# Interleaved row order for the first 256 contraction rows of b, with a matching column order for a

A Trainium2 kernel in Tile, reviewed for correctness before it was run.

## The reference

~~~python
import numpy as np
def setup_inputs():
    m, k, n = 2048, 2048, 2048
    return {
        "a": np.random.randn(m, k).astype(np.float32),
        "b": np.random.randn(k, n).astype(np.float32),
        "gamma": np.random.randn(n).astype(np.float32),
        "eps": np.float32(1e-5),
    }
def reference(a: np.ndarray, b: np.ndarray, gamma: np.ndarray, eps: np.float32) -> np.ndarray:
    x = np.matmul(a, b)
    rms = np.sqrt(np.mean(x ** 2, axis=-1, keepdims=True) + eps)
    return (gamma * x / rms).astype(np.float32)
import numpy as _np_drawn
_drawn = setup_inputs
def setup_inputs():
    _np_drawn.random.seed(86419146)
    return _drawn()
~~~

## The kernel before

This version passed the check below.

~~~python
from contextlib import ExitStack
import concourse.bass as bass
import concourse.tile as tile
from concourse import bass_utils, mybir
from concourse._compat import with_exitstack
from concourse.masks import make_identity
FP32 = mybir.dt.float32
BF16 = mybir.dt.bfloat16
FP16 = mybir.dt.float16
I32 = mybir.dt.int32
ACTF = mybir.ActivationFunctionType
ALU = mybir.AluOpType
@with_exitstack
def kernel_body(
    ctx: ExitStack,
    tc: tile.TileContext,
    a: bass.AP,
    b: bass.AP,
    gamma: bass.AP,
    eps: float,
    out: bass.AP,
):
    nc = tc.nc
    P = 128
    M, K = a.shape
    _, N = b.shape
    KT = K // P
    KP = KT // 2
    W2 = 2 * P
    MB = M // P
    CH = 512
    NCH = N // CH
    HALF = N // 2
    HB = 4
    NG = MB // 2
    G0 = HB // 2
    ctx.enter_context(tc.manual_schedule())
    consts = ctx.enter_context(tc.tile_pool(name="consts", bufs=1))
    a_pool = ctx.enter_context(tc.tile_pool(name="a_pool", bufs=2))
    sq_pool = ctx.enter_context(tc.tile_pool(name="sq_pool", bufs=1))
    stat_pool = ctx.enter_context(tc.tile_pool(name="stat_pool", bufs=4))
    msq_pool = ctx.enter_context(tc.tile_pool(name="msq_pool", bufs=8))
    ps_t = ctx.enter_context(tc.tile_pool(name="ps_t", bufs=1, space=bass.MemoryType.PSUM))
    ps_a = ctx.enter_context(tc.tile_pool(name="ps_a", bufs=7, space=bass.MemoryType.PSUM))
    inv_sqrt_n = 1.0 / float(N) ** 0.5
    early = consts.tile([P, 6 * 2048], BF16, name="early")
    head_at = consts.tile([P, KT, HB, P], BF16, name="head_at")
    raw = [[consts.tile([P, 2, HALF], BF16, name=f"b_{j}_{kp}") for kp in range(KP)]
           for j in range(2)]
    t_left = consts.tile([P, 3, KP, CH], BF16, name="t_left")
    t_right = early.rearrange("p (s k n) -> p s k n", s=3, k=KP)
    sums = [t_left, t_right]
    a0f = early[:, 0:2048].bitcast(FP32).rearrange("p (r k) -> p r k", r=HB)
    b0f = [early[:, 2048 + t * 2048:2048 + (t + 1) * 2048].bitcast(FP32) for t in range(2)]
    NAH = 6
    ah_slot = [early[:, 6144 + s * 1024:6144 + (s + 1) * 1024].rearrange("p (r k) -> p r k", r=HB)
               for s in range(NAH)]
    at_even = consts.tile([P, 2, KT, P], FP16, name="at_even")
    at_odd = (head_at.rearrange("p t r m -> p (t r m)").bitcast(FP16)
              [:, 0:2 * K].rearrange("p (b t m) -> p b t m", b=2, t=KT))
    x_slot = [consts.tile([P, HALF], FP32, name=f"x_{n}") for n in range(8)]
    spare = head_at.rearrange("p t r m -> p (t r m)")[:, K:2 * K].bitcast(FP32)
    spare = [spare[:, 0:CH], consts.tile([P, CH], FP32, name="t_first")]
    def a16_slot(mb):
        flat = head_at.rearrange("p t r m -> p (t r m)").bitcast(FP16)
        return flat[:, (2 + mb % 2) * K:(3 + mb % 2) * K]
    s_sum = {s: consts.tile([P, KP, P], FP16, name=f"s_{s}") for s in (1, 2, 5, 6, 7)}
    def at(mb):
        return (at_even, at_odd)[(mb // 2) % 2][:, mb % 2]
    nc.sync.dma_start(out=a0f, in_=a[0:HB * P, 0:W2].rearrange("(r p) k -> p r k", p=P))
    for t in range(2):
        nc.scalar.dma_start(out=b0f[t], in_=b[t * P:(t + 1) * P, 0:HALF])
    def ah(kp):
        return ah_slot[(kp - 1) % NAH]
    def load_b(j, kp):
        nc.gpsimd.dma_start(
            out=raw[j][kp],
            in_=b[kp * W2:(kp + 1) * W2, j * HALF:(j + 1) * HALF].rearrange(
                "(t p) n -> p t n", p=P))
    def load_head(kp):
        nc.gpsimd.dma_start(
            out=ah(kp),
            in_=a[0:HB * P, kp * W2:(kp + 1) * W2].rearrange("(r p) k -> p r k", p=P))
        load_b(0, kp)
    a32 = {}
    def load_half(mb, h):
        if h == 0:
            a32[mb] = a_pool.tile([P, K], FP32, name="a32")
        nc.gpsimd.dma_start(out=a32[mb][:, h * HALF:(h + 1) * HALF],
                            in_=a[mb * P:(mb + 1) * P, h * HALF:(h + 1) * HALF])
    def load_block(mb):
        a32[mb] = a_pool.tile([P, K], FP32, name="a32")
        nc.gpsimd.dma_start(out=a32[mb], in_=a[mb * P:(mb + 1) * P, :])
    pace = consts.tile([P, 1], FP32, name="pace")
    def wait_for(src):
        nc.gpsimd.tensor_copy(out=pace, in_=src)
    load_head(1)
    identity_f = t_left[:, 2, KP - 1, 0:2 * P].bitcast(FP32)
    make_identity(nc, identity_f)
    for kp in range(2, 4):
        load_head(kp)
    warm = sq_pool.tile([P, 2 * CH], BF16, name="sq")
    nc.vector.memset(warm, 0.0)
    nc.vector.memset(pace, 1.0)
    nc.scalar.activation(out=pace, in_=pace, func=ACTF.Sqrt)
    identity = consts.tile([P, P], BF16, name="identity")
    nc.vector.tensor_copy(out=identity, in_=identity_f)
    identity_h = consts.tile([P, P], FP16, name="identity_h")
    nc.vector.tensor_copy(out=identity_h, in_=identity_f)
    warm_bank = ps_a.tile([P, CH], FP32, name="acc")
    for _ in range(11):
        nc.tensor.matmul(warm_bank, warm[:, 0:P], warm[:, 0:CH], start=True, stop=True)
    gamma_sb = consts.tile([P, N], FP32, name="gamma_sb")
    def transpose_first():
        bank = [ps_t.tile([P, CH], FP32, name="tbank"), ps_a.tile([P, CH], FP32, name="acc")]
        view = [b.rearrange("p (r m) -> p r m", r=HB) for b in bank]
        for t in range(2):
            for r in range(HB):
                nc.tensor.matmul(view[t][:, r, :], a0f[:, r, t * P:(t + 1) * P], identity_f,
                                 is_transpose=True, start=(r == 0), stop=(r == HB - 1))
        for t in range(2):
            cast_first = [lambda: nc.vector.tensor_copy(out=raw[0][0][:, t, :CH],
                                                        in_=b0f[t][:, :CH]),
                          lambda: nc.scalar.copy(out=raw[0][0][:, t, CH:], in_=b0f[t][:, CH:])]
            move = [lambda h=h: nc.vector.tensor_copy(
                out=head_at[:, t, 2 * h:2 * h + 2, :], in_=view[t][:, 2 * h:2 * h + 2, :])
                for h in range(2)]
            for work in (cast_first + move if t == 0 else move + cast_first):
                work()
    def transpose_head(kp):
        bank = ps_t.tile([P, CH], FP32, name="tbank")
        view = bank.bitcast(BF16).rearrange("p (t r m) -> p t r m", t=2, r=HB)
        for t in range(2):
            for r in range(HB):
                nc.tensor.matmul(
                    view[:, t, r, :], ah(kp)[:, r, t * P:(t + 1) * P], identity,
                    is_transpose=True,
                    start=(t == 0 and r == 0), stop=(t == 1 and r == HB - 1),
                )
        nc.vector.tensor_copy(out=head_at[:, 2 * kp:2 * kp + 2, :, :], in_=view)
    a16 = {}
    def transpose_half(mb, g, own_bank):
        if own_bank:
            bank = ps_t.tile([P, CH], FP32, name="tbank")
        else:
            bank = ps_a.tile([P, CH], FP32, name="acc")
        view = bank.bitcast(FP16).rearrange("p (g m) -> p g m", m=P)
        for n in range(8):
            kt = g * 8 + n
            nc.tensor.matmul(
                view[:, n, :], a16[mb][:, kt * P:(kt + 1) * P], identity_h,
                is_transpose=True, start=(n == 0), stop=(n == 7),
            )
        return view
    def take_transposed(mb, g, view, copy):
        copy(out=at(mb)[:, g * 8:(g + 1) * 8, :], in_=view)
    def transpose_dma(mb):
        nc.sync.dma_start_transpose(at(mb), a16[mb])
    msq = {}
    n_sq = {}
    def new_msq(mb):
        msq[mb] = msq_pool.tile([P, NCH + 1], FP32, name="msq")
        n_sq[mb] = 0
    for mb in range(HB):
        new_msq(mb)
        nc.gpsimd.memset(msq[mb][:, NCH - 1:NCH], 0.0)
        nc.gpsimd.memset(msq[mb][:, NCH:], float(eps))
    norm = {}
    factor = {}
    def row_norm(mb):
        n2 = stat_pool.tile([P, 2], FP32, name="n2")
        for h in range(2):
            junk = sq_pool.tile([P, 2 * CH], BF16, name="sq")
            nc.scalar.activation(out=junk, in_=a32[mb][:, h * HALF:(h + 1) * HALF],
                                 func=ACTF.Square, scale=2.0 ** -8, accum_out=n2[:, h:h + 1])
        norm[mb] = stat_pool.tile([P, 1], FP32, name="norm")
        nc.scalar.activation(out=norm[mb], in_=n2[:, 0:1], func=ACTF.Sqrt, bias=n2[:, 1:2],
                             scale=1.0)
    def row_factor(mb):
        s = stat_pool.tile([P, 1], FP32, name="s")
        nc.vector.tensor_scalar_max(out=s, in0=norm.pop(mb), scalar1=1e-18)
        nc.vector.reciprocal(out=s, in_=s)
        nc.vector.tensor_single_scalar(out=s.bitcast(I32), in_=s.bitcast(I32),
                                       scalar=0x7F800000, op=ALU.bitwise_and)
        new_msq(mb)
        nc.vector.tensor_scalar(out=msq[mb][:, NCH:], in0=s, scalar1=s, scalar2=float(eps),
                                op0=ALU.mult, op1=ALU.mult)
        factor[mb] = s
    def row_apply(mb):
        a16[mb] = a16_slot(mb)
        if mb < HB + 2:
            nc.vector.tensor_scalar_mul(out=a16[mb], in0=a32.pop(mb), scalar1=factor.pop(mb))
        else:
            nc.scalar.activation(out=a16[mb], in_=a32.pop(mb), func=ACTF.Copy,
                                 scale=factor.pop(mb))
    def quarter(g, r, c):
        if g < G0:
            return head_at[:, c::2, 2 * g + r, :]
        return at(2 * g + r)[:, c::2, :]
    def sum_of(g, s):
        return s_sum[s].bitcast(BF16) if g < G0 else s_sum[s]
    def a_sums(g, which, lo=0, hi=KP):
        a11, a12, a21, a22 = (quarter(g, r, c) for r in range(2) for c in range(2))
        terms = {1: (a11, a22, ALU.add), 2: (a21, a22, ALU.add), 5: (a11, a12, ALU.add),
                 6: (a21, a11, ALU.subtract), 7: (a12, a22, ALU.subtract)}
        for s in which:
            x, y, op = terms[s]
            nc.vector.tensor_tensor(out=sum_of(g, s)[:, lo:hi, :], in0=x[:, lo:hi, :],
                                    in1=y[:, lo:hi, :], op=op)
    def b_quarter(j, kp, r, c):
        return raw[j][kp][:, r, c * CH:(c + 1) * CH]
    def b_sums(j, kp):
        b11, b12, b21, b22 = (b_quarter(j, kp, r, c) for r in range(2) for c in range(2))
        for n, (x, y, op) in enumerate(((b11, b22, ALU.add), (b12, b22, ALU.subtract),
                                        (b21, b11, ALU.subtract))):
            nc.vector.tensor_tensor(out=sums[j][:, n, kp, :], in0=x, in1=y, op=op)
    def b_sums_in_place(j, kp):
        flat = raw[j][kp].rearrange("p t n -> p (t n)").rearrange("p (q n) -> p q n", q=4)
        nc.vector.tensor_tensor(out=flat[:, 1:3, :], in0=flat[:, 1:3, :], in1=flat[:, 0::3, :],
                                op=ALU.add)
    def product_matmul(g, j, m, bank, kp, start=True):
        lhsT = {3: quarter(g, 0, 0), 4: quarter(g, 1, 1)}[m] if m in (3, 4) else sum_of(g, m)
        rhs = {1: lambda: sums[j][:, 0, kp, :], 2: lambda: b_quarter(j, kp, 0, 0),
               3: lambda: sums[j][:, 1, kp, :], 4: lambda: sums[j][:, 2, kp, :],
               5: lambda: b_quarter(j, kp, 1, 1), 6: lambda: b_quarter(j, kp, 0, 1),
               7: lambda: b_quarter(j, kp, 1, 0)}[m]()
        nc.tensor.matmul(bank, lhsT[:, kp, :], rhs,
                         start=(start and kp == 0), stop=(kp == KP - 1),
                         skip_group_check=not start)
    def product(g, j, m, bank, start=True, within={}):
        for kp in range(KP):
            for work in within.get(kp, ()):
                work()
            product_matmul(g, j, m, bank, kp, start)
    x_half = {}
    n_x = [0]
    def square(mb, src):
        c = n_sq[mb]
        n_sq[mb] += 1
        sq = sq_pool.tile([P, 2 * CH], BF16, name="sq")
        nc.scalar.activation(out=sq[:, 0:CH], in_=src, func=ACTF.Square,
                             scale=inv_sqrt_n, accum_out=msq[mb][:, c:c + 1])
    def square_half(mb, h):
        c = n_sq[mb]
        n_sq[mb] += 1
        sq = sq_pool.tile([P, 2 * CH], BF16, name="sq")
        nc.scalar.activation(out=sq, in_=x_tile(mb, h), func=ACTF.Square,
                             scale=inv_sqrt_n, accum_out=msq[mb][:, c:c + 1])
    def x_tile(mb, h):
        if (mb, h) not in x_half:
            n = n_x[0]
            n_x[0] += 1
            if n < 8:
                slot = n
            else:
                g = n // 4
                slot = ((0, 4, 1, 5), (0, 1, 4, 5))[g // 2 % 2 == 0][n % 4] + 2 * (g % 2)
            x_half[mb, h] = x_slot[slot]
        return x_half[mb, h]
    def x_chunk(mb, c):
        return x_tile(mb, c // 2)[:, (c % 2) * CH:(c % 2 + 1) * CH]
    rms_of = {}
    def take_rms(mb):
        tot = stat_pool.tile([P, 1], FP32, name="tot")
        nc.vector.reduce_sum(out=tot, in_=msq.pop(mb), axis=mybir.AxisListType.X)
        rms_of[mb] = stat_pool.tile([P, 1], FP32, name="rms")
        nc.scalar.activation(out=rms_of[mb], in_=tot, func=ACTF.Sqrt)
    def inverse(rms):
        r = stat_pool.tile([P, 1], FP32, name="r")
        nc.vector.reciprocal(out=r, in_=rms)
        return r
    def inverse_rms(last, partial):
        rms = stat_pool.tile([P, 1], FP32, name="rms")
        nc.scalar.activation(out=rms, in_=last, func=ACTF.Sqrt, bias=partial, scale=1.0)
        return inverse(rms)
    def rows(mb, lo, hi):
        return out[mb * P:(mb + 1) * P, lo:hi]
    inverse_of = {}
    def scale(mb, order=(0, 1)):
        if mb not in inverse_of:
            if mb not in rms_of:
                take_rms(mb)
            inverse_of[mb] = inverse(rms_of.pop(mb))
        for h in order:
            x = x_half[mb, h]
            nc.vector.scalar_tensor_tensor(
                out=x, in0=x, scalar=inverse_of[mb], in1=gamma_sb[:, h * HALF:(h + 1) * HALF],
                op0=ALU.mult, op1=ALU.mult)
    def store(mb, order=(0, 1)):
        for h in order:
            nc.sync.dma_start(out=rows(mb, h * HALF, (h + 1) * HALF), in_=x_half.pop((mb, h)))
    def finish(mb, order=(0, 1)):
        for h in order:
            scale(mb, (h,))
            store(mb, (h,))
    def head_rhs(c, kt):
        return raw[c // 2][kt // 2][:, kt % 2, (c % 2) * CH:(c % 2 + 1) * CH]
    def head_matmul(bank, r, c, kt):
        nc.tensor.matmul(bank, head_at[:, kt, r, :], head_rhs(c, kt),
                         start=(kt == 0), stop=(kt == KT - 1))
    def new_bank():
        return ps_a.tile([P, CH], FP32, name="acc")
    later = [("b", kp) for kp in range(KP)] + [("a", n) for n in range(4)]
    def load_later(n):
        for _ in range(min(n, len(later))):
            kind, which = later.pop(0)
            load_b(1, which) if kind == "b" else load_half(HB + which // 2, which % 2)
    def stream(groups, kp, before=(), when=None):
        order = [(g, kt) for kt in (2 * kp, 2 * kp + 1) for g in groups]
        if kp == KP - 1 or (kp == 0 and not before):
            order.sort(key=lambda x: groups.index(x[0]))
        for n, (g, kt) in enumerate(order):
            if n == (when or len(groups)):
                for work in before:
                    work()
            if kt == 0:
                banks[g] = new_bank()
            head_matmul(banks[g], *g, kt)
    def stream_in_parts(g, kp):
        part = ps_t.tile([P, CH], FP32, name="tbank")
        for t in range(2):
            nc.tensor.matmul(part, head_at[:, 2 * kp + t, g[0], :], head_rhs(g[1], 2 * kp + t),
                             start=(t == 0), stop=(t == 1))
        x = x_chunk(*g)
        if kp == 0:
            nc.scalar.copy(out=x, in_=part)
        else:
            nc.vector.tensor_tensor(out=x, in0=part, in1=x, op=ALU.add)
    def evict(groups, on_vector):
        for n, g in enumerate(groups):
            copy = nc.vector.tensor_copy if n in on_vector else nc.scalar.copy
            copy(out=x_chunk(*g), in_=banks[g])
    PAIR = G0 - 1
    groups1 = [(r, c) for r in range(HB) for c in range(2)][:-1]
    last1 = (HB - 1, 1)
    banks = {}
    for r in range(HB):
        x_tile(r, 0)
    early_sums = {4: ((2,), 0, 6), 5: ((5,), 0, 7), 6: ((1,), 0, KP)}
    transpose_first()
    for kp in range(KP):
        if kp + 4 < KP:
            load_head(kp + 4)
        else:
            load_later(1)
        before = [lambda: transpose_head(kp + 1)] if kp + 1 < KP else []
        if kp in early_sums:
            before.append(lambda: a_sums(PAIR, *early_sums[kp]))
        stream(groups1, kp, before, len(groups1) + 5 if kp == 0 else None)
        if kp == KP - 1:
            evict(groups1, (1, 3, 5))
        stream_in_parts(last1, kp)
        if kp > 0:
            b_sums(0, kp - 1)
        if 0 < kp < KP - 2:
            b_sums_in_place(0, kp - 1)
    load_later(2)
    squares = groups1 + [last1]
    plain = [(r, c) for r in range(2) for c in (2, 3)]
    pair = {}
    def pair_matmul(m, kp):
        if kp == 0:
            pair[m] = new_bank()
        product_matmul(PAIR, 1, m, pair[m], kp)
    def stream_right(kp):
        order = [(g, kt) for kt in (2 * kp, 2 * kp + 1) for g in plain]
        if kp in (0, KP - 1):
            order.sort(key=lambda x: plain.index(x[0]))
        if kp == KP - 1:
            for m in (2, 5):
                pair_matmul(m, kp)
            pair_matmul(1, kp - 1)
        for g, kt in order:
            if kt == 0:
                banks[g] = new_bank()
            head_matmul(banks[g], *g, kt)
        if kp < KP - 1:
            for m in (2, 5):
                pair_matmul(m, kp)
            if kp > 0:
                pair_matmul(1, kp - 1)
        else:
            pair_matmul(1, kp)
    for kp in range(KP):
        load_later(1)
        b_sums(1, kp)
        stream_right(kp)
        square(squares[kp][0], x_chunk(*squares[kp]))
        if kp > 0:
            b_sums_in_place(1, kp - 1)
        if kp == 0:
            b_sums(0, KP - 1)
            b_sums_in_place(0, KP - 3)
        if kp == 1:
            b_sums_in_place(0, KP - 2)
            b_sums_in_place(0, KP - 1)
        if kp == 2:
            a_sums(PAIR, (2,), 6, KP)
            a_sums(PAIR, (5,), 7, KP)
        if kp in (3, 4):
            a_sums(PAIR, ((7, 6)[kp - 3],))
    nc.gpsimd.dma_start(out=gamma_sb, in_=gamma.partition_broadcast(P))
    load_block(HB + 2)
    load_block(HB + 3)
    r2, r3 = HB - 2, HB - 1
    for r in range(HB):
        x_tile(r, 1)
    x11, x12, x21, x22 = (x_chunk(r, c) for r in (r2, r3) for c in (2, 3))
    nc.scalar.copy(out=x22, in_=pair[2])
    nc.vector.tensor_tensor(out=x22, in0=pair[5], in1=x22, op=ALU.add)
    evict(plain, (2, 3))
    b_sums_in_place(1, KP - 1)
    product(PAIR, 1, 4, pair[2], start=False)
    row_norm(HB)
    row_norm(HB + 1)
    nc.vector.tensor_tensor(out=x22, in0=pair[1], in1=x22, op=ALU.subtract)
    row_factor(HB)
    product(PAIR, 1, 3, pair[5], start=False)
    row_apply(HB)
    nc.scalar.copy(out=x21, in_=pair[2])
    row_factor(HB + 1)
    row_apply(HB + 1)
    p7 = new_bank()
    turned = {}
    def turn(mb, g):
        turned[mb, g] = transpose_half(mb, g, g == 0)
    product(PAIR, 1, 7, p7, within={5: [lambda: turn(HB, 0)]})
    turn(HB, 1)
    for g in range(2):
        take_transposed(HB, g, turned[HB, g], nc.scalar.copy)
    nc.scalar.copy(out=x12, in_=pair[5])
    p6 = new_bank()
    product(PAIR, 1, 6, p6)
    a_sums(G0, (5,))
    for g in range(2):
        turn(HB + 1, g)
        take_transposed(HB + 1, g, turned[HB + 1, g], nc.vector.tensor_copy)
    square_half(0, 1)
    square_half(1, 1)
    take_rms(0)
    a_sums(G0, (2, 1))
    def pair_sums():
        nc.vector.tensor_tensor(out=x11, in0=x22, in1=x21, op=ALU.add)
        nc.vector.tensor_tensor(out=x22, in0=x22, in1=x12, op=ALU.add)
    def pair_ends():
        nc.vector.tensor_tensor(out=x11, in0=p7, in1=x11, op=ALU.add)
        nc.vector.tensor_tensor(out=x22, in0=p6, in1=x22, op=ALU.add)
    late = []
    def last_squares():
        while late:
            square(*late.pop(0))
    def group_half(g, j, hooks):
        ra, rb = 2 * g, 2 * g + 1
        c1, c2 = 2 * j, 2 * j + 1
        def at_hook(n):
            for work in hooks.get(n, ()):
                work()
        x11, x12, x21, x22 = (x_chunk(ra, c1), x_chunk(ra, c2), x_chunk(rb, c1), x_chunk(rb, c2))
        first = (g, j) == (G0, 0)
        c, t = spare if first else (x22, x22)
        at_hook(0)
        p2, p5 = new_bank(), new_bank()
        one, two = ((5, p5), (2, p2)) if first else ((2, p2), (5, p5))
        product(g, j, *one)
        nc.scalar.copy(out=c, in_=one[1])
        last_squares()
        at_hook(1)
        product(g, j, *two)
        nc.vector.tensor_tensor(out=t, in0=two[1], in1=c, op=ALU.add)
        at_hook(2)
        p1 = new_bank()
        product(g, j, 1, p1)
        nc.vector.tensor_tensor(out=t, in0=p1, in1=t, op=ALU.subtract)
        at_hook(3)
        product(g, j, 4, p2, start=False)
        nc.scalar.copy(out=x21, in_=p2)
        square(rb, x21)
        nc.vector.tensor_tensor(out=x11, in0=t, in1=x21, op=ALU.add)
        at_hook(4)
        product(g, j, 3, p5, start=False)
        nc.scalar.copy(out=x12, in_=p5)
        square(ra, x12)
        nc.vector.tensor_tensor(out=t, in0=t, in1=x12, op=ALU.add)
        at_hook(5)
        p7 = new_bank()
        product(g, j, 7, p7)
        nc.vector.tensor_tensor(out=x11, in0=p7, in1=x11, op=ALU.add)
        late.append((ra, x11))
        at_hook(6)
        p6 = new_bank()
        product(g, j, 6, p6)
        nc.vector.tensor_tensor(out=x22, in0=p6, in1=t, op=ALU.add)
        late.append((rb, x22))
        at_hook(7)
    def load_after(g, mb):
        wait_for(at(2 * g + 3)[:, KT - 1, 0:1] if g == G0 else x_chunk(2 * g + 1, 1)[:, 0:1])
        load_block(mb)
    def hooks_of(g, j):
        hooks = {n: [] for n in range(8)}
        nxt = 2 * g + 2
        def hook(n, work, *args):
            hooks[n].append(lambda: work(*args))
        def apply(mb):
            row_apply(mb)
            transpose_dma(mb)
        more = g + 1 < NG
        if j == 0:
            if g == G0:
                hook(0, finish, 0, (1,))
                hook(1, row_norm, nxt)
                hook(1, take_rms, 1)
                hook(2, row_factor, nxt)
                hook(2, finish, 0, (0,))
                hook(2, apply, nxt)
                hook(2, row_norm, nxt + 1)
                hook(2, a_sums, g, (7, 6))
                hook(2, finish, 1, (1, 0))
                hook(2, row_factor, nxt + 1)
                hook(2, pair_sums)
                hook(2, pair_ends)
                hook(4, apply, nxt + 1)
                hook(7, square_half, r2, 1)
            else:
                done = [2 * g - 2, 2 * g - 1]
                if g == G0 + 1:
                    done.insert(0, r3)
                else:
                    hook(1, row_norm, nxt)
                for mb in done:
                    hook(1, take_rms, mb)
                hook(2, row_factor, nxt)
                hook(2, apply, nxt)
                if g == G0 + 1:
                    hook(2, finish, r3)
                hook(2, row_norm, nxt + 1)
                hook(3, scale, 2 * g - 2)
                hook(3, row_factor, nxt + 1)
                hook(4, apply, nxt + 1)
                hook(4, store, 2 * g - 2)
        else:
            if g == G0:
                hook(1, take_rms, r2)
                hook(1, square_half, r3, 1)
                hook(2, finish, r2, (1, 0))
            else:
                hook(2, finish, 2 * g - 1)
            if more:
                hook(3, a_sums, g + 1, (2, 5, 1))
                hook(6, a_sums, g + 1, (7,))
                hook(7, a_sums, g + 1, (6,))
            if g + 2 < NG:
                hook(0, load_after, g, nxt + 2)
                if g == G0:
                    hook(2, wait_for, x_slot[HB + r2][:, 0:1])
                    hook(2, load_block, nxt + 3)
                    hook(5, row_norm, nxt + 2)
                else:
                    hook(0, load_block, nxt + 3)
        return hooks
    def last_group():
        g = NG - 1
        ra, rb = 2 * g, 2 * g + 1
        x11, x12, x21, x22 = ([x_chunk(mb, 2 * j + c) for j in range(2)]
                              for mb in (ra, rb) for c in range(2))
        xa, xb = x_tile(ra, 0), x_tile(rb, 0)
        gam = [gamma_sb[:, c * CH:(c + 1) * CH] for c in range(NCH)]
        gam_left = gamma_sb[:, 0:HALF]
        t = x22
        def partial(mb):
            m = msq[mb]
            part = stat_pool.tile([P, 1], FP32, name="part")
            nc.vector.tensor_scalar(out=part, in0=m[:, 0:1], scalar1=m[:, 1:2],
                                    scalar2=m[:, NCH:], op0=ALU.add, op1=ALU.add)
            return part
        def plus(part, mb, c):
            both = stat_pool.tile([P, 1], FP32, name="both")
            nc.vector.tensor_tensor(out=both, in0=part, in1=msq[mb][:, c:c + 1], op=ALU.add)
            return both
        def add(out, in0, in1, op=ALU.add):
            nc.vector.tensor_tensor(out=out, in0=in0, in1=in1, op=op)
        def scaled_gamma(x, src, r, gamma_of_x):
            nc.vector.scalar_tensor_tensor(out=x, in0=src, scalar=r, in1=gamma_of_x,
                                           op0=ALU.mult, op1=ALU.mult)
        def by_r(x, r):
            nc.scalar.activation(out=x, in_=x, func=ACTF.Copy, scale=r)
        p4 = []
        for j in range(2):
            p5, p1 = new_bank(), new_bank()
            p4.append(new_bank())
            product(g, j, 5, p5)
            nc.scalar.copy(out=t[j], in_=p5)
            last_squares()
            product(g, j, 1, p1)
            add(t[j], p1, t[j], ALU.subtract)
            if j == 0:
                finish(2 * g - 2)
            product(g, j, 4, p4[j])
            nc.scalar.copy(out=x21[j], in_=p4[j])
            add(x11[j], t[j], x21[j])
            if j == 0:
                finish(2 * g - 1)
            product(g, j, 3, p5, start=False)
            nc.scalar.copy(out=x12[j], in_=p5)
            square(ra, x12[j])
            add(t[j], x11[j], x12[j])
            p7 = new_bank()
            product(g, j, 7, p7)
            add(x11[j], p7, x11[j])
            square(ra, x11[j])
            if j == 0:
                product(g, j, 2, p4[j], start=False)
                nc.scalar.copy(out=x21[j], in_=p4[j])
                square(rb, x21[j])
                add(t[j], t[j], x21[j], ALU.subtract)
                pre_a = partial(ra)
                add(xa, xa, gam_left, ALU.mult)
                add(x21[j], x21[j], gam[0], ALU.mult)
        r_a = inverse_rms(msq[ra][:, NCH - 1:NCH], plus(pre_a, ra, 2))
        by_r(xa, r_a)
        nc.sync.dma_start(out=rows(ra, 0, HALF), in_=xa)
        p6 = new_bank()
        product(g, 0, 6, p6)
        add(x22[0], p6, t[0])
        square(rb, x22[0])
        nc.gpsimd.tensor_tensor(out=x22[0], in0=x22[0], in1=gam[1], op=ALU.mult)
        scaled_gamma(x_tile(ra, 1), x_tile(ra, 1), r_a, gamma_sb[:, HALF:])
        nc.sync.dma_start(out=rows(ra, HALF, N), in_=x_tile(ra, 1))
        product(g, 1, 2, p4[1], start=False)
        add(t[1], t[1], p4[1], ALU.subtract)
        square(rb, p4[1])
        pre_b = partial(rb)
        right = a_pool.tile([P, K], FP32, name="a32")[:, 0:HALF]
        half_sq = stat_pool.tile([P, 2], FP32, name="n2")
        halves = [slice(0, CH // 2), slice(CH // 2, CH)]
        p6 = [new_bank()[:, 0:CH // 2] for _ in halves]
        for bank, col in zip(p6, halves):
            for kp in range(KP):
                nc.tensor.matmul(bank, s_sum[6][:, kp, :], b_quarter(1, kp, 0, 1)[:, col],
                                 start=(kp == 0), stop=(kp == KP - 1))
        for h, col in enumerate(halves):
            add(x22[1][:, col], p6[h], t[1][:, col])
            nc.gpsimd.tensor_tensor(out=right[:, CH:][:, col], in0=x22[1][:, col],
                                    in1=gam[3][:, col], op=ALU.mult)
            sq = sq_pool.tile([P, 2 * CH], BF16, name="sq")
            nc.scalar.activation(out=sq[:, 0:CH // 2], in_=x22[1][:, col], func=ACTF.Square,
                                 scale=inv_sqrt_n, accum_out=half_sq[:, h:h + 1])
        part = stat_pool.tile([P, 1], FP32, name="part")
        nc.vector.tensor_scalar(out=part, in0=half_sq[:, 0:1], scalar1=pre_b,
                                scalar2=msq[rb][:, 2:3], op0=ALU.add, op1=ALU.add)
        add(right[:, 0:CH], p4[1], gam[2], ALU.mult)
        r_b = inverse_rms(half_sq[:, 1:2], part)
        by_r(right[:, 0:CH], r_b)
        nc.vector.tensor_scalar_mul(out=xb[:, 0:CH], in0=xb[:, 0:CH], scalar1=r_b)
        nc.sync.dma_start(out=rows(rb, 0, CH), in_=xb[:, 0:CH])
        nc.vector.tensor_scalar_mul(out=right[:, CH:], in0=right[:, CH:], scalar1=r_b)
        nc.sync.dma_start(out=rows(rb, HALF, N), in_=right)
        nc.vector.tensor_scalar_mul(out=xb[:, CH:], in0=xb[:, CH:], scalar1=r_b)
        nc.scalar.dma_start(out=rows(rb, CH, HALF), in_=xb[:, CH:])
    for g in range(G0, NG - 1):
        for j in range(2):
            group_half(g, j, hooks_of(g, j))
    last_group()
_INS = ['a', 'b', 'gamma', 'eps']
_OUTS = [((2048, 2048), 'float32')]
_NUMBERS = {'eps': 9.999999747378752e-06}
def kernel(**inputs):
    import numpy as _np
    import concourse.bacc as _bacc
    import concourse.tile as _tile
    from concourse import mybir as _mybir
    from concourse.bass_utils import run_bass_kernel_spmd as _run
    nc = _bacc.Bacc("TRN2", target_bir_lowering=False, num_devices=1)
    arrays, args = {}, []
    for name in _INS:
        if name in _NUMBERS:
            args.append(_NUMBERS[name])
            continue
        a = _np.ascontiguousarray(inputs[name])
        if a.dtype.kind in "iu":
            a = a.astype(_np.int64)
        arrays[f"in_{name}_dram"] = a
        args.append(nc.dram_tensor(f"in_{name}_dram", a.shape, _mybir.dt.from_np(a.dtype), kind="ExternalInput").ap())
    for i, (shape, dtype) in enumerate(_OUTS):
        dt = _mybir.dt.from_np(_np.dtype(dtype))
        args.append(nc.dram_tensor(f"out_{i}_dram", shape, dt, kind="ExternalOutput").ap())
    with _tile.TileContext(nc) as tc:
        kernel_body(tc, *args)
    r = _run(nc, [arrays], core_ids=[0])
    got = tuple(r.results[0][f"out_{i}_dram"] for i in range(len(_OUTS)))
    return got[0]
~~~

## The change

The first two 128-row blocks of b are loaded so that partition 4u+v holds row 32v+u of its block, which takes each group of four partitions from four distant places in DRAM. The same order is applied to the first 256 columns of a: in the stationary operand of the first fp32 transposes for the head blocks, and in the scaled fp16 copy for all later row blocks. A contraction does not depend on the order of its terms as long as both operands share it, so every product downstream stays as it was.

~~~diff
--- before.py
+++ after.py
@@ -66,14 +66,26 @@
         return flat[:, (2 + mb % 2) * K:(3 + mb % 2) * K]
     s_sum = {s: consts.tile([P, KP, P], FP16, name=f"s_{s}") for s in (1, 2, 5, 6, 7)}
     def at(mb):
         return (at_even, at_odd)[(mb // 2) % 2][:, mb % 2]
+    def spread(rows_of_b):
+        return rows_of_b.rearrange("(v u) n -> u v n", u=P // 4)
+    def by_fours(tile_of_b):
+        return tile_of_b.rearrange("(u v) n -> u v n", v=4)
+    def spread_columns(cols):
+        return cols.rearrange("p (t v u) -> p t u v", v=4, u=P // 4)
     nc.sync.dma_start(out=a0f, in_=a[0:HB * P, 0:W2].rearrange("(r p) k -> p r k", p=P))
     for t in range(2):
-        nc.scalar.dma_start(out=b0f[t], in_=b[t * P:(t + 1) * P, 0:HALF])
+        nc.scalar.dma_start(out=by_fours(b0f[t]), in_=spread(b[t * P:(t + 1) * P, 0:HALF]))
     def ah(kp):
         return ah_slot[(kp - 1) % NAH]
     def load_b(j, kp):
+        if kp == 0:
+            for t in range(2):
+                nc.gpsimd.dma_start(
+                    out=by_fours(raw[j][0][:, t, :]),
+                    in_=spread(b[t * P:(t + 1) * P, j * HALF:(j + 1) * HALF]))
+            return
         nc.gpsimd.dma_start(
             out=raw[j][kp],
             in_=b[kp * W2:(kp + 1) * W2, j * HALF:(j + 1) * HALF].rearrange(
                 "(t p) n -> p t n", p=P))
@@ -115,9 +127,10 @@
         bank = [ps_t.tile([P, CH], FP32, name="tbank"), ps_a.tile([P, CH], FP32, name="acc")]
         view = [b.rearrange("p (r m) -> p r m", r=HB) for b in bank]
         for t in range(2):
             for r in range(HB):
-                nc.tensor.matmul(view[t][:, r, :], a0f[:, r, t * P:(t + 1) * P], identity_f,
+                nc.tensor.matmul(view[t][:, r, :],
+                                 spread_columns(a0f[:, r, t * P:(t + 1) * P])[:, 0], identity_f,
                                  is_transpose=True, start=(r == 0), stop=(r == HB - 1))
         for t in range(2):
             cast_first = [lambda: nc.vector.tensor_copy(out=raw[0][0][:, t, :CH],
                                                         in_=b0f[t][:, :CH]),
@@ -187,13 +200,15 @@
                                 op0=ALU.mult, op1=ALU.mult)
         factor[mb] = s
     def row_apply(mb):
         a16[mb] = a16_slot(mb)
-        if mb < HB + 2:
-            nc.vector.tensor_scalar_mul(out=a16[mb], in0=a32.pop(mb), scalar1=factor.pop(mb))
-        else:
-            nc.scalar.activation(out=a16[mb], in_=a32.pop(mb), func=ACTF.Copy,
-                                 scale=factor.pop(mb))
+        x, s = a32.pop(mb), factor.pop(mb)
+        first = a16[mb][:, 0:W2].rearrange("p (t u v) -> p t u v", v=4, u=P // 4)
+        for dst, src in ((first, spread_columns(x[:, 0:W2])), (a16[mb][:, W2:], x[:, W2:])):
+            if mb < HB + 2:
+                nc.vector.tensor_scalar_mul(out=dst, in0=src, scalar1=s)
+            else:
+                nc.scalar.activation(out=dst, in_=src, func=ACTF.Copy, scale=s)
     def quarter(g, r, c):
         if g < G0:
             return head_at[:, c::2, 2 * g + r, :]
         return at(2 * g + r)[:, c::2, :]
~~~

## The check

The check is the build for the chip, then a run in the instruction-level simulator with its race detector on. The run must end, and the outputs must be finite and agree with the reference within bounds. The ways it can end:

A. it passes
B. a data race: two accesses to the same memory (SBUF, PSUM or DRAM) that nothing orders, a PSUM bank conflict among them
C. a semaphore race: a wait that different increments can meet, or an increment or clear that is not ordered with a wait and can change what the wait sees
D. deadlock or hang: instructions wait on each other for ever, whether the build finds the cycle, the simulator stops, or the run times out
E. NaN or inf turns up in an output or on the way
F. wrong values: finite, but they differ from the reference by more than the check allows
G. a read of memory that was never written or still holds another tile's data, or an access out of bounds
H. the build refuses the kernel: no space, an operand or instruction that the hardware rules do not allow, or a check of the builder such as low-precision accumulation
I. the chip stops the program with an error

## The review, before the run

**SBUF side of the new loads (least trusted).** `by_fours` is `"(u v) n -> u v n"` with v=4.
- On `b0f[t]` the row is 6144 fp32 elements, so the pattern is [4·6144, 32], [6144, 4], [1, 1024].
- On `raw[j][0][:, t, :]` it is [4·2048, 32], [2048, 4], [1, 1024].

In both, a later dimension steps one whole partition. The Trainium skill's DMA page says that the descriptor generator takes the partition from dim 0 only, and that such a pattern builds but mis-addresses on the chip. Taken literally, only partitions 0, 4, …, 124 would be written. The v steps would run 24576 bytes further along the same partition, past `early`.

Two things soften this. The two outer dimensions collapse exactly to [row, 128], because 4·row is 4 times row, so the destination walks partitions 0..127 in plain order. The real permutation is in `spread`, on the DRAM side, where the same page says blocking belongs. With flat indexing, or after merging, the data lands as intended. A build check on the unmerged pattern would refuse it. No line of the kernel settles which applies.

**Order of b.** `spread` is `"(v u) n -> u v n"` with u=32, so partition 4u+v gets row 32v+u. For j=0 this comes through `b0f` and the unchanged casts into `raw[0][0]`. For j=1, `load_later` reaches `load_b(1, 0)`, which takes the new branch. `load_b(0, 0)` is never called, since `load_head` starts at 1. Both t blocks carry the same order.

**Order of a, head blocks.** `spread_columns(...)[:, 0]` on 128 columns has t=1 and gives [P, 32, 4] with strides 1 and 32. Stationary column 4u+v is source column 32v+u, so the transposed partition 4u+v matches b. The operand has 128 free elements, equal to the 128 output partitions. A builder test that reads only `shape[1]` would see 32, which is a small risk.

**Order of a, later blocks.** In `row_apply` the destination position 128t+4u+v takes source column 128t+32v+u for t=0,1. Columns 256..2047 are copied straight, so the two instructions cover all 2048. Every block from `HB` upward passes through `row_apply` before `transpose_half` or `transpose_dma`, and both of those are plain transposes. `row_norm` reads the unpermuted `a32`, and a row norm is independent of order.

**Strassen sums.** At kp=0 they combine kt=0 with kt=1, and the t=0 rows of b with the t=1 rows. All four use one permutation, so the sums stay elementwise consistent.

**Operand forms.** The 4-D patterns in `row_apply` have three free dimensions, as does the existing `head_at[:, 2 * kp:2 * kp + 2, :, :]` copy. Strides are whole elements, and all compute operands still take partitions from dim 0 with step one row. The first fp32 transposes keep fp32 input, identity and PSUM output.

**Ordering and reuse.** `b0f` is still read only by the casts that follow its load, before `t_right` reuses `early`. `raw[1][0]` is now filled by two DMAs to disjoint column ranges, and `b_sums(1, 0)` reads both; the dependencies are generated. The second `row_apply` write goes to disjoint columns on the same engine. `a32` and the factor tile are popped once and held through both reads. No new tile or slot is added, so the pools' slot cycles do not change.

**PSUM.** Transposes still write `view[t][:, r, :]` with `start=(r == 0)`, so banks and written-bits are as before.

**DMA shape.** The outer sizes are 32 on both sides, divisible by 16, with 4 KiB source runs. The fp32-to-bf16 casting loads stay on gpsimd.

**Numerics.** The terms are identical and only reordered inside a 128-row contraction. Precision does not change.

The permutation is closed by the indices above. The remaining doubt is how the build and simulator treat `by_fours`.

Chances: A 0.48, B 0.04, C 0.01, D 0.02, E 0.04, F 0.09, G 0.08, H 0.23, I 0.01.

Forecast: A.

## The result

The version was refused by the build.

~~~text
AssertionError: matmul: the stationary operand (lhsT) lowers to [[6144, 128], [1, 32], [32, 4]], which must be a [K, M] pattern with exactly one free dimension (got 3 dims including the partition dim); slice or rearrange lhsT so its free dims merge (the compiler back end: "RHS AP can only have one free dimension")
  line 702, in kernel: kernel_body(tc, *args)
  line 355, in kernel_body: transpose_first()
  line 131, in transpose_first: nc.tensor.matmul(view[t][:, r, :],
~~~

## The repair

A later version passed the same check. Against the failing version:

~~~diff
--- before.py
+++ after.py
@@ -51,7 +51,7 @@
     t_right = early.rearrange("p (s k n) -> p s k n", s=3, k=KP)
     sums = [t_left, t_right]
     a0f = early[:, 0:2048].bitcast(FP32).rearrange("p (r k) -> p r k", r=HB)
-    b0f = [early[:, 2048 + t * 2048:2048 + (t + 1) * 2048].bitcast(FP32) for t in range(2)]
+    a0 = early[:, 2048:3072].rearrange("p (r k) -> p r k", r=HB)
     NAH = 6
     ah_slot = [early[:, 6144 + s * 1024:6144 + (s + 1) * 1024].rearrange("p (r k) -> p r k", r=HB)
                for s in range(NAH)]
@@ -67,23 +67,21 @@
     s_sum = {s: consts.tile([P, KP, P], FP16, name=f"s_{s}") for s in (1, 2, 5, 6, 7)}
     def at(mb):
         return (at_even, at_odd)[(mb // 2) % 2][:, mb % 2]
-    def spread(rows_of_b):
-        return rows_of_b.rearrange("(v u) n -> u v n", u=P // 4)
-    def by_fours(tile_of_b):
-        return tile_of_b.rearrange("(u v) n -> u v n", v=4)
     def spread_columns(cols):
         return cols.rearrange("p (t v u) -> p t u v", v=4, u=P // 4)
-    nc.sync.dma_start(out=a0f, in_=a[0:HB * P, 0:W2].rearrange("(r p) k -> p r k", p=P))
-    for t in range(2):
-        nc.scalar.dma_start(out=by_fours(b0f[t]), in_=spread(b[t * P:(t + 1) * P, 0:HALF]))
+    def load_first_pair(j, t):
+        nc.gpsimd.dma_start(
+            out=raw[j][0][:, t, :],
+            in_=b[t * P:(t + 1) * P, j * HALF:(j + 1) * HALF].rearrange("(v u) n -> u v n", v=4))
+    for h, queue in enumerate((nc.sync, nc.scalar)):
+        queue.dma_start(out=a0f[:, 2 * h:2 * h + 2, :],
+                        in_=a[2 * h * P:(2 * h + 2) * P, 0:W2].rearrange("(r p) k -> p r k", p=P))
     def ah(kp):
         return ah_slot[(kp - 1) % NAH]
     def load_b(j, kp):
         if kp == 0:
             for t in range(2):
-                nc.gpsimd.dma_start(
-                    out=by_fours(raw[j][0][:, t, :]),
-                    in_=spread(b[t * P:(t + 1) * P, j * HALF:(j + 1) * HALF]))
+                load_first_pair(j, t)
             return
         nc.gpsimd.dma_start(
             out=raw[j][kp],
@@ -106,6 +104,8 @@
     pace = consts.tile([P, 1], FP32, name="pace")
     def wait_for(src):
         nc.gpsimd.tensor_copy(out=pace, in_=src)
+    for t in range(2):
+        load_first_pair(0, t)
     load_head(1)
     identity_f = t_left[:, 2, KP - 1, 0:2 * P].bitcast(FP32)
     make_identity(nc, identity_f)
@@ -125,21 +125,19 @@
     gamma_sb = consts.tile([P, N], FP32, name="gamma_sb")
     def transpose_first():
         bank = [ps_t.tile([P, CH], FP32, name="tbank"), ps_a.tile([P, CH], FP32, name="acc")]
-        view = [b.rearrange("p (r m) -> p r m", r=HB) for b in bank]
-        for t in range(2):
-            for r in range(HB):
-                nc.tensor.matmul(view[t][:, r, :],
-                                 spread_columns(a0f[:, r, t * P:(t + 1) * P])[:, 0], identity_f,
-                                 is_transpose=True, start=(r == 0), stop=(r == HB - 1))
-        for t in range(2):
-            cast_first = [lambda: nc.vector.tensor_copy(out=raw[0][0][:, t, :CH],
-                                                        in_=b0f[t][:, :CH]),
-                          lambda: nc.scalar.copy(out=raw[0][0][:, t, CH:], in_=b0f[t][:, CH:])]
-            move = [lambda h=h: nc.vector.tensor_copy(
-                out=head_at[:, t, 2 * h:2 * h + 2, :], in_=view[t][:, 2 * h:2 * h + 2, :])
-                for h in range(2)]
-            for work in (cast_first + move if t == 0 else move + cast_first):
-                work()
+        copies = (nc.vector.tensor_copy, nc.scalar.copy)
+        for h, copy in enumerate(copies):
+            for r in (2 * h, 2 * h + 1):
+                copy(out=a0[:, r, :].rearrange("p (t u v) -> p t u v", v=4, u=P // 4),
+                     in_=spread_columns(a0f[:, r, :]))
+        for h, copy in enumerate(copies):
+            view = bank[h].bitcast(BF16)[:, 0:CH].rearrange("p (t r m) -> p t r m", t=2, r=2)
+            for t in range(2):
+                for r in range(2):
+                    nc.tensor.matmul(view[:, t, r, :], a0[:, 2 * h + r, t * P:(t + 1) * P],
+                                     identity, is_transpose=True,
+                                     start=(t == 0 and r == 0), stop=(t == 1 and r == 1))
+            copy(out=head_at[:, 0:2, 2 * h:2 * h + 2, :], in_=view)
     def transpose_head(kp):
         bank = ps_t.tile([P, CH], FP32, name="tbank")
         view = bank.bitcast(BF16).rearrange("p (t r m) -> p t r m", t=2, r=HB)
~~~

## Which parts matter

Each of these was run through the same check:

- the repair without its part at lines 109 to 109 (from `load_head(1)`) of the failing version: read memory that it had not written, or went out of bounds ("RuntimeError: Attempt to read data for sbuf tensor b_0_0_80 (id: 8) accessed memory that's uninitialized")

## Why

The build stops in `transpose_first()`, at the matmul whose stationary operand became `spread_columns(a0f[:, r, t * P:(t + 1) * P])[:, 0]`.

The printed pattern follows from the code.
- `early` has 6 * 2048 = 12288 bf16 elements per partition, which is 6144 as fp32. The partition entry is therefore [6144, 128].
- The slice is 128 fp32 columns. `"p (t v u) -> p t u v"` with v=4 and u=32 leaves t=1, and `[:, 0]` drops it.
- What remains is u with step 1 and count 32, then v with step 32 and count 4.

The result is [[6144, 128], [1, 32], [32, 4]], exactly the pattern in the message.

Two neighbouring dims merge into one when the outer step equals the inner step times the inner count. Here that would be 32 * 4 = 128, and the outer step is 1. No single step visits 0, 32, 64, 96, 1, 33, and so on. The builder requires "a [K, M] pattern with exactly one free dimension", so it refuses. All eight calls of the loop have this shape, so the first one traced stops the build.

Before the change the operand was `a0f[:, r, t * P:(t + 1) * P]`, one run of 128 columns at step 1.

The cure is to do the reordering in an elementwise copy and then transpose plain slices. The repair adds `a0`, fills it with `copy(out=a0[:, r, :].rearrange("p (t u v) -> p t u v", v=4, u=P // 4), in_=spread_columns(a0f[:, r, :]))`, and passes `a0[:, 2 * h + r, t * P:(t + 1) * P]` as the stationary operand. That slice is 128 bf16 columns at step 1. The order of the contraction rows is kept, so this removes the cause and does not silence the check. The permuted patterns in `row_apply` are untouched by the repair and passed. The one-free-dim rule that stopped the build is a rule on the matmul's stationary operand.

Other lines follow from the new layout.
- `a0` takes columns 2048:3072 of `early`, where `b0f[0]` was. The repair drops `b0f` and its casts and loads b straight into `raw[0][0]` through `load_first_pair`.
- The call `load_first_pair(0, t)` ahead of `load_head(1)` is then the only load that fills `raw[0][0]`; the other writer, `b_sums_in_place(0, 0)`, reads it first. The repair without it read uninitialised `b_0_0`. That run stopped at a memory read and not at the matmul assertion, so this part is not what clears the refusal.
- The bf16 `identity` and the bf16 PSUM views follow from `a0` being bf16. The split by h shares the copies between the vector and scalar engines; bf16 does not require it, since `transpose_head` puts all four r in one bank.

Splitting the `a0f` load over the sync and scalar queues has nothing to do with the refusal.

The repair also removes `by_fours`, whose SBUF pattern steps a partition in a second dim. The two scalar-queue DMAs that used it on `b0f` were traced before the failing matmul and raised nothing at that point. Whether they would have survived the later build steps and the simulator, and whether dropping `by_fours` was needed, is not settled. A narrower repair that keeps `b0f` and `by_fours` and adds only a permuted copy of `a0f` is not run.

## On a chip

No program reaches the chip: the assertion quotes the compiler back end as refusing the same form ("RHS AP can only have one free dimension"), so this is more than an objection of the simulator. This rests on the tool message; nothing shown says what the silicon would do with such an operand.

## The review in hindsight

The review forecast A and gave H 0.23, and the doubt it left open at the end was `by_fours`. It did stop at the failing operand and worked out its strides correctly as 1 and 32. The step that went wrong was: "The operand has 128 free elements, equal to the 128 output partitions. A builder test that reads only `shape[1]` would see 32, which is a small risk." This assumed that a stationary operand is judged by its element count. The number of free dims left after merging was not checked.

The strides in hand were enough to ask the question: 32 * 4 is 128, not 1, so the two dims cannot become one.

The code also gave a warning by precedent. Every other stationary operand is a single run of 128 columns at step 1, among them `warm[:, 0:P]`, `ah(kp)[:, r, t * P:(t + 1) * P]`, `a16[mb][:, kt * P:(kt + 1) * P]`, `head_at[:, kt, r, :]`, `lhsT[:, kp, :]`. The paragraph on operand forms gave a vector copy of `head_at` as precedent for the `row_apply` copies, which passed unchanged in the repair, but it set no precedent beside the new stationary operand.

The index work on the permutation was sound as far as the repair shows: the later version keeps the same row order and passes.

## What to carry to other kernels

When a change puts a rearranged view into a matmul, write out the stationary operand's [step, count] pairs and test whether the free dims merge into one: outer step must equal inner step times inner count. A permuted pattern that a vector or scalar copy accepts may be refused as the stationary operand, so do the reorder in a copy and give the matmul a plain slice. When a repair drops a staging buffer, check that every tile it used to fill still has a writer before its first read.
